# Two-layer conditioned transformer with hybrid attention and expert-choice feed-forward

A Trainium2 kernel in raw Bass, and a series of changes to it. Each change is traced through the code, then its result is given.

The kernel is written as one program per engine, and each program walks the layers in a Python loop. The sync engine streams weight units into the 12 slots of `ring`; `landed` counts 16 per load of a slot, and the tensor engine returns one `free` per unit it has used. In each layer the engines normalise and project blocks of 128 tokens, rotate queries and keys, run attention and a gated convolution, and route tokens to 16 experts. In the expert phase the pool engine gathers rows by indirect DMA and scatter-adds the results into `residual`, the tensor engine multiplies into PSUM banks, and the scalar and vector engines apply the gate. Stage semaphores, offset per layer by `Layer.base`, order the engines against each other, and `dlink`, `alink` and `plink` order an engine's instructions against its own earlier ones.

## The inputs

The reference program's inputs, by name, type and shape:

~~~text
x: float32 [1, 512, 1024]
c: float32 [1, 1024]
ctx: float32 [1, 256, 1024]
c_ctx: float32 [1024]
w_ada: float32 [2, 1024, 6144]
b_ada: float32 [2, 6144]
norm1: float32 [2, 1024]
norm2: float32 [2, 1024]
w_in: float32 [2, 1024, 2304]
w_out: float32 [2, 1024, 1024]
attn_sink: float32 [2, 8]
conv_w: float32 [2, 3, 256]
diff_lambda: float32 [2, 4, 32]
diff_subln: float32 [2, 64]
router: float32 [2, 1024, 16]
w_gate: float32 [2, 16, 1024, 1024]
w_up: float32 [2, 16, 1024, 1024]
w_down: float32 [2, 16, 1024, 1024]
norm_final: float32 [1024]
~~~

## The kernel

This version passes the check below. Parts that the changes do not touch are left out, as marked.

~~~python
import math
from contextlib import ExitStack
import numpy as np
import concourse.bass as bass
from concourse import mybir
F32 = mybir.dt.float32
F32R = mybir.dt.float32r
BF16 = mybir.dt.bfloat16
U32 = mybir.dt.uint32
ALU = mybir.AluOpType
ACT = mybir.ActivationFunctionType
AX_X = mybir.AxisListType.X
P = 128
GRID_W = 64
ROPE_THETA = 10000.0
EPS = 1e-6
MASKED = -1e30
RING = 12
SLOT = 2048
HEAD = 64
DIFF = 32
CAPACITY_FACTOR = 2
CONV_W = 3
SMALL_LOADS = 10
# ... lines 25 to 39 left out
def build_program(nc, x, c, ctx, c_ctx, w_ada, b_ada, norm1, norm2, w_in, w_out, attn_sink, conv_w,
                  diff_lambda, diff_subln, router, w_gate, w_up, w_down, norm_final, rope, out):
    DEPTH, D, PROJ = w_in.shape
    SEQ, CTX = x.shape[1], ctx.shape[1]
    NX, NC = SEQ // P, CTX // P
    NB = NX + NC
    T = NB * P
    KD = D // P
    NE = router.shape[2]
    F = w_gate.shape[3]
    KF = F // P
    CAPX, CAPC = CAPACITY_FACTOR * SEQ // NE, CAPACITY_FACTOR * CTX // NE
    CAP = CAPX + CAPC
    HW = attn_sink.shape[1]
    NKV = HW // 4
    PAIRS = HW // 2
    HD = conv_w.shape[2] // (2 * DIFF)
    NG = 2 * HD
    assert (D, F, KD, NX, NC, NE, HW, HD, PROJ) == (1024, 1024, 8, 4, 2, 16, 8, 4, 2304)
    assert (CAPX, CAPC) == (64, 32)
    UNITS_E = 12
    es = ExitStack()
    def sb(name, shape, dt=F32):
        return es.enter_context(nc.sbuf_tensor(name, shape, dt))
    def sem(name):
        return es.enter_context(nc.semaphore(name))
    res = nc.dram_tensor("residual", (T, D), F32, kind="Internal").ap()
    xnd = nc.dram_tensor("normed_rows", (T, D), F32, kind="Internal").ap()
# ... lines 68 to 70 left out
    BIG = 7680
    def area(off, *dims):
        n = int(np.prod(dims))
        ap = arena[:, off:off + n]
        if len(dims) == 2:
            ap = ap.rearrange("p (a b) -> p a b", a=dims[0])
        return ap
    hT = area(0, 8, T)
    PT = [area(4 * T, 6, P), area(5 * T, 6, P)]
# ... lines 80 to 86 left out
    WK = BIG + 14592
# ... lines 88 to 93 left out
    PADX, PADC = SEQ + 2, CTX + 2
# ... lines 95 to 112 left out
    xs = [area(BIG + 5120 + 8 * CAP * n, 8, CAP) for n in range(2)]
    hTs = area(BIG + 5120 + 16 * CAP, 6, P)
    ident = sb("ident", [P, P])
    identb = sb("identb", [P, P], BF16)
    masks = sb("masks", [P, 2, P], BF16)
    halves = sb("halves", [P, P])
    sel = sb("sel", [48, NE])
    eps = sb("eps", [P, 1])
    packr = arena[0:62, 0:P]
    packb = arena[0:96, P:2 * P]
    pack = sb("pack", [P, 62])
    bcol = sb("bcol", [P, DEPTH, 48])
    cs = sb("cs", [P, KD, 2])
    modrow = sb("modrow", [2, 512])
    mod = sb("mod", [P, DEPTH, 48, 2])
    acol = sb("acol", [P, DEPTH, 2, KD, 2])
    sinkb = sb("sinkb", [P, DEPTH, HW])
    lamr = arena[:, 2 * P:2 * P + DEPTH * 4 * DIFF]
    lamp = sb("lamp", [P, DEPTH, 2, DIFF])
    lam2 = sb("lam2", [P, DEPTH, 2])
    nlam = sb("nlam", [P, DEPTH])
    sublc = sb("sublc", [P, DEPTH])
    stat = sb("stat", [P, 3, NB])
    smx = sb("smx", [P, 3, 8])
    rout = sb("rout", [P, DEPTH, KD, NE])
    aff = sb("aff", [P, NB, NE])
    affm = sb("affm", [P, 2, NB])
    aff48 = sb("aff48", [P, NX, 48])
    vals = sb("vals", [48, CAPX])
    idx = sb("idx", [48, CAPX], U32)
    vpad = sb("vpad", [48, P])
    ipad = sb("ipad", [48, P])
    hpad = sb("hpad", [48, P])
    gT = sb("gT", [P, 2, NE])
    iT = sb("iT", [CAP, NE], U32)
    jT = sb("jT", [P, 2, NE], U32)
    gcur = sb("gcur", [P, 2])
    gidx = sb("gidx", [CAP, 1], U32)
    sidx = sb("sidx", [P, 2], U32)
    perch = sb("perch", [1, 5, 2])
    psum = es.enter_context(nc.psum_tensor("psum", [P, 4096], F32))
    def bank(b, n=512, off=0):
        return psum[:, b * 512 + off:b * 512 + off + n]
    units = []
    where = {}
    def plan(key, srcs):
        where[key] = len(units)
        units.extend(srcs)
    def ada_units(l, g):
        v = w_ada[l].rearrange("(h k p) n -> h p k n", p=P, k=4)
        return [(v[h, :, :, g * 512:(g + 1) * 512], 4) for h in range(2)]
    def win_units(l):
        v = w_in[l].rearrange("(k p) n -> p k n", p=P)
        order = [0, 1, 2, 6, 7, 8, 3, 5, 4]
        return [(v[:, :, 256 * j:256 * j + 256], 8) for j in order]
    def wout_units(l):
        v = w_out[l].rearrange("(h k p) n -> h p k n", p=P, k=2)
        return [(v[h], 2) for h in range(4)]
    ADA_REST = [(0, g) for g in range(4, 12)] + [(l, g) for l in range(1, DEPTH) for g in range(12)]
# ... lines 172 to 181 left out
    landed = [sem(f"ring_landed{s}") for s in range(RING)]
    def slot(n, k):
        return ring[:, n % RING, :].rearrange("p (k m) -> p k m", k=k)
    def arrive(e, n):
        e.wait_ge(landed[n % RING], 16 * (n // RING + 1))
    s_const = sem("const_made")
    s_cload = sem("const_loaded")
    s_rout = sem("router_loaded")
    s_pack = sem("pack_transposed")
    s_packc = sem("pack_copied")
    s_cs = sem("silu_ready")
    s_row = sem("ada_row")
    s_adaT = sem("ada_transposed")
    s_col = sem("ada_col")
# ... lines 196 to 206 left out
    chains = {"d": 0, "a": 0, "p": 0}
    def dlink(e, ins):
        chains["d"] += 1
        ins.then_inc(dch, 1)
        e.wait_ge(dch, chains["d"])
    def alink(e, ins):
        chains["a"] += 1
        ins.then_inc(ach, 1)
        e.wait_ge(ach, chains["a"])
    def plink(e, ins):
        chains["p"] += 1
        ins.then_inc(pch, 1)
        e.wait_ge(pch, chains["p"])
    def nq(l):
        return NB if l < DEPTH - 1 else NX
# ... lines 222 to 246 left out
    ATT = [attention(l) for l in range(DEPTH)]
# ... lines 248 to 266 left out
    SIGNALS = [signals(l) for l in range(DEPTH)]
    stage_sem = {name: sem(name) for name in SIGNALS[0]}
    class Layer:
        def __init__(self, l):
            self.base = {name: sum(SIGNALS[j][name] for j in range(l)) for name in stage_sem}
        def __getitem__(self, name):
            return stage_sem[name]
        def __call__(self, name, value):
            return stage_sem[name], value + self.base[name]
    LS = [Layer(l) for l in range(DEPTH)]
# ... lines 277 to 279 left out
    ADA_AT = {1 + every * n: n for n in range(len(ADA_REST))}
    def mixc(k):
        return convo[:, k - 4, :] if k in (4, 5) else hT[:, k, :]
    def toks(b):
        return slice(b * P, (b + 1) * P)
    def stream(b):
        return 0 if b < NX else 1
    def lam_init(l):
        return 0.8 - 0.6 * math.exp(-0.3 * l)
    def done_a(l, t):
        return LS[l]("pa", t + 1) if t < NB - 1 else (free, where[("win", l)] + 3)
    def done_b(l, t):
        return LS[l]("pb", t + 1) if t < NB - 1 else (free, where[("win", l)] + 6)
    def done_c(l, j):
        return LS[l]("pc", j // 2 + 1) if j % 2 == 0 else (free, where[("win", l)] + 7 + j // 2)
    def done_o(l, t):
        return LS[l]("po", t + 1) if t < nq(l) - 1 else (free, where[("wout", l)] + 4)
    GATE0, UP, GATE, DOWN, DOWN_LAST = 0, 4, 8, 12, 8
    PAIR_LOOPS = (NE - 2) // 2
    def unit_no(l, e, m):
        return e * UNITS_E + (where[("exp", l)] + m)
    def body_experts(eng):
        yield 0, 0
        with eng.Fori(0, PAIR_LOOPS) as i:
            yield i * 2 + 1, 1
            yield i * 2 + 2, 0
    def column(t, e):
        return t[:, e:e + 1] if isinstance(e, int) else t[:, bass.ds(e, 1)]
    ada_order = [(0, g) for g in range(4)] + ADA_REST
    block = es.enter_context(nc.Block())
    @block.sync
    def _(sp):
        def load(n):
            if n >= RING:
                sp.wait_ge(free, n - RING + 1)
            src, k = units[n]
            sp.dma_start(slot(n, k), src).then_inc(landed[n % RING], 16)
        n = 0
        sp.wait_ge(s_cload, 16 * SMALL_LOADS)
        for l in range(DEPTH):
# ... lines 320 to 327 left out
            def load_matrix(which, expert, e, m0):
                for q in range(4):
                    m = base + m0 + q
                    sp.wait_ge(free, unit_no(l, e, m0 + q) + (1 - RING))
                    src = wv[which][expert, q] if isinstance(expert, int) else wv[which][bass.ds(expert, 1), q]
                    sp.dma_start(slot(m, 2), src).then_inc(landed[m % RING], 16)
            load_matrix(0, 0, 0, GATE0)
            for e, _ in body_experts(sp):
                load_matrix(1, e, e, UP)
                load_matrix(0, e + 1, e, GATE)
                load_matrix(2, e, e, DOWN)
            load_matrix(1, NE - 1, NE - 1, UP)
            load_matrix(2, NE - 1, NE - 1, DOWN_LAST)
            n = base + UNITS_E * NE
    @block.gpsimd
    def _(pool):
        pool.memset(ident[:], 0.0)
        pool.memset(identb[:], 0.0)
        pool.memset(masks[:], 0.0)
        pool.memset(sel[:], 0.0)
        pool.memset(eps[:], EPS)
        pool.memset(vpad[:], 0.0)
        pool.memset(hpad[:], 0.0)
        pool.memset(perch[:], 0.0)
        pool.memset(aff48[:], -1.0)
        plink(pool, pool.memset(ipad[:], 0.0))
        for t in (ident, identb):
            pool.affine_select(out=t[:], in_=t[:], compare_op=ALU.not_equal, fill=1.0, base=0,
                               pattern=[[-1, P]], channel_multiplier=1)
        pool.affine_select(out=masks[:, 0, :], in_=masks[:, 0, :], compare_op=ALU.is_ge, fill=MASKED, base=0,
                           pattern=[[1, P]], channel_multiplier=-1)
        pool.affine_select(out=masks[:, 1, :], in_=masks[:, 1, :], compare_op=ALU.is_ge, fill=MASKED, base=0,
                           pattern=[[-1, P]], channel_multiplier=1)
        plink(pool, pool.affine_select(out=sel[:], in_=sel[:], compare_op=ALU.not_equal, fill=1.0, base=0,
                                       pattern=[[-1, NE]], channel_multiplier=1))
        pool.affine_select(out=sel[:], in_=sel[:], compare_op=ALU.not_equal, fill=1.0, base=-32,
                           pattern=[[-1, NE]], channel_multiplier=1).then_inc(s_const, 1)
        for l in range(DEPTH):
            L = LS[l]
            def rows(b):
                if l == 0:
                    return x[0, toks(b), :] if b < NX else ctx[0, (b - NX) * P:(b - NX + 1) * P, :]
                return res[toks(b), :]
# ... lines 371 to 401 left out
            quarters_of = res.rearrange("t (j n) -> (t j) n", j=4)
            def gather():
                pool.indirect_dma_start(out=xg[0:n_tok, :], out_offset=None, in_=xnd,
                                        in_offset=bass.IndirectOffsetOnAxis(ap=gidx[0:n_tok, 0:1], axis=0)
                                        ).then_inc(L["gat"], 16)
            gather()
            pool.wait_ge(*L("gat", 16))
            pool.wait_ge(*L("xt", 1))
            plink(pool, pool.tensor_copy(gidx[0:n_tok, :], iT[0:n_tok, 1:2]))
            gather()
            pool.sem_inc(L["yf"], 1)
            def idle(n):
                return pool.tensor_tensor(perch[:, n, :], perch[:, 4, :], perch[:, 4, :], ALU.add)
            def add_latent():
                pool.indirect_dma_start(out=halves_of,
                                        out_offset=bass.IndirectOffsetOnAxis(ap=sidx[:, 0:1], axis=0),
                                        in_=yg[:, 0:512], in_offset=None, compute_op=ALU.add
                                        ).then_inc(L["sc"], 16)
            def add_context():
                pool.indirect_dma_start(out=quarters_of,
                                        out_offset=bass.IndirectOffsetOnAxis(ap=sidx[:, 1:2], axis=0),
                                        in_=yg[:, 512:768], in_offset=None, compute_op=ALU.add
                                        ).then_inc(L["sk"], 16)
            both = l < DEPTH - 1
            gi_e = 3 if both else 2
            with pool.Fori(0, NE - 2) as e:
# ... lines 428 to 430 left out
                pool.wait_ge(*L("gi", e * gi_e + 1))
                idle(0)
                gather()
                pool.wait_ge(*L("yg", e + 1))
                pool.tensor_copy(sidx[:, 0:1], jT[:, 0, bass.ds(e, 1)]).then_inc(L["gi"], 1)
                if both:
                    pool.tensor_copy(sidx[:, 1:2], jT[:, 1, bass.ds(e, 1)]).then_inc(L["gi"], 1)
                pool.wait_ge(*L("gi", e * gi_e + gi_e))
                idle(1)
                add_latent()
                if both:
                    add_context()
                    pool.wait_ge(*L("sk", e * 16 + 16))
                    idle(3)
                pool.wait_ge(*L("sc", e * 16 + 16))
                idle(2).then_inc(L["yf"], 1)
            for e in (NE - 2, NE - 1):
                pool.wait_ge(*L("yg", e + 1))
                plink(pool, pool.tensor_copy(sidx[:], jT[:, :, e]))
                add_latent()
                if both:
                    add_context()
                    pool.wait_ge(*L("sk", e * 16 + 16))
                pool.wait_ge(*L("sc", e * 16 + 16))
                idle(2).then_inc(L["yf"], 1)
        pool.wait_ge(*LS[DEPTH - 1]("sc", 16 * NE))
        pool.dma_start(g1row[0], norm_final.rearrange("(a n) -> a n", a=1).broadcast_to([P, D])).then_inc(s_nf, 16)
# ... lines 458 to 467 left out
    def _(act):
# ... lines 469 to 471 left out
                 (packr[32:48, :], norm2.rearrange("l (k p) -> (l k) p", p=P)),
                 (packr[48:60, :], conv_w.rearrange("l j (k p) -> (l j k) p", p=P)),
                 (packr[60:62, 0:64], diff_subln), (packr[60:62, 64:128], diff_subln),
                 (packb, b_ada.rearrange("l (k p) -> (l k) p", p=P)),
                 (sinkb[:].rearrange("p l h -> p (l h)"),
                  attn_sink.rearrange("(a l) h -> a (l h)", a=1).broadcast_to([P, DEPTH * HW])),
                 (lamr, diff_lambda.rearrange("(a l) j d -> a (l j d)", a=1).broadcast_to([P, DEPTH * 4 * DIFF]))]
        assert len(loads) == SMALL_LOADS
        for o, i in loads:
            act.dma_start(o, i).then_inc(s_cload, 16)
        for l in range(DEPTH):
            act.dma_start(rout[:, l], router[l].rearrange("(k p) e -> p k e", p=P)).then_inc(s_rout, 16)
        act.wait_ge(s_packc, 1)
        act.activation(cs[:].rearrange("p k s -> p s k"), pack[:, 0:16].rearrange("p (s k) -> p s k", s=2),
                       ACT.Silu).then_inc(s_cs, 1)
        act.wait_ge(s_lamx, 1)
        act.activation(lam2[:], lam2[:], ACT.Exp).then_inc(s_lam, 1)
        act.wait_ge(s_const, 1)
        for l in range(DEPTH):
            L = LS[l]
            for i in range(NB + 2):
                if i < NB:
                    t, s = i, stream(i)
                    act.wait_ge(*L(f"nx{t % 3}", 16 * (t // 3 + 1)))
                    alink(act, act.activation(n_j, n_x[t % 3], ACT.Square, accum_out=stat[:, 0, t:t + 1]))
                    act.activation(stat[:, 1, t:t + 1], stat[:, 0, t:t + 1], ACT.Sqrt, bias=eps[:], scale=1.0 / D
# ... lines 498 to 500 left out
                    for k in range(4, 8):
                        ins = act.activation(hT[:, k, toks(t)], bank(1, P, (k - 4) * P), ACT.Identity,
                                             bias=mod[:, l, k, s:s + 1], scale=acol[:, l, 0, k, s:s + 1])
                    ins.then_inc(L["ha"], 1)
                if 1 <= i <= NB:
# ... lines 506 to 577 left out
            for i in range(nq(l) + 1):
# ... lines 579 to 587 left out
                if i >= 1:
# ... lines 589 to 592 left out
                    for k in range(4, 8):
                        ins = act.activation(o_h[t % 2][:, k, :], bank(5, P, (k - 4) * P), ACT.Identity,
                                             bias=mod[:, l, 24 + k, s:s + 1], scale=acol[:, l, 1, k, s:s + 1])
                    ins.then_inc(L["oa"], 1)
                if i < nq(l):
# ... lines 598 to 603 left out
            def silu(e, units_done):
                act.wait_ge(free, units_done)
                act.activation(sg[:, 0:n_col], psum[:, 1024:1024 + n_col], ACT.Silu).then_inc(L["silu"], 1)
            for e, _ in body_experts(act):
                silu(e, unit_no(l, e, UP) if isinstance(e, int) and e == 0
                     else unit_no(l, e, GATE + 4 - UNITS_E))
# ... lines 610 to 616 left out
    def _(pe):
        mm, tr = pe.matmul, pe.transpose
        pe.wait_ge(s_const, 1)
        pe.wait_ge(s_cload, 16 * SMALL_LOADS)
        tr(bank(0, 62), packr, ident[0:62, 0:62])
        tr(bank(1, 96), packb, ident[0:96, 0:96]).then_inc(s_pack, 1)
        pe.wait_ge(s_cs, 1)
        def ada_mm(gi):
            l, g = ada_order[gi]
            if gi:
                pe.wait_ge(s_col, gi)
            n = where[("ada", l, g)]
            for k in range(KD):
                if k % 4 == 0:
                    arrive(pe, n + k // 4)
                ins = mm(psum[0:2, 7 * 512:], cs[:, k, :], slot(n + k // 4, 4)[:, k % 4, :], start=k == 0,
                         stop=k == KD - 1)
                if k % 4 == 3:
                    ins.then_inc(free, 1)
        def ada_tr(gi):
            pe.wait_ge(s_row, gi + 1)
            for j in range(4):
                ins = tr(bank(7, 2, 2 * j), modrow[:, j * P:(j + 1) * P], ident[0:2, 0:2])
            ins.then_inc(s_adaT, 1)
        for gi in range(4):
            ada_mm(gi)
            ada_tr(gi)
        for l in range(DEPTH):
            L = LS[l]
            last = l == DEPTH - 1
            win = where[("win", l)]
            for i in range(NB + 2):
                if i < NB:
                    t = i
                    pe.wait_ge(*L("xn", t + 1))
                    if t >= 1:
                        pe.wait_ge(*L("hd", t))
                        pe.wait_ge(*L("ha", t))
                    for k in range(KD):
                        ins = tr(bank(k // 4, P, (k % 4) * P), n_n[t % 2][:, k * P:(k + 1) * P], ident[:])
                    ins.then_inc(L["nt"], 1)
                if 1 <= i <= NB:
# ... lines 659 to 666 left out
                    for j in range(3):
# ... lines 668 to 671 left out
                        dst = bank(2 + t % 2, 256, 256 * j) if j < 2 else bank(4 + t % 2, 256)
                        for k in range(KD):
                            ins = mm(dst, hT[:, k, toks(t)], slot(win + j, 8)[:, k, :], start=k == 0, stop=k == KD - 1)
                        if t == (NX if last and j < 2 else NB) - 1:
                            ins.then_inc(free, 1)
                        elif j == 2:
                            ins.then_inc(L["pa"], 1)
                if i >= 2:
# ... lines 680 to 687 left out
                    if t < nq(l):
                        for a in range(4):
                            tr(bank(6, P, a * P), rq[t % 2][:, a * P:(a + 1) * P], ident[:])
                    tr(bank(7, P), rk[t % 2], ident[:]).then_inc(L["ta"], 1)
            for i in range(NB + 1):
                if i < NB:
# ... lines 694 to 834 left out
            for i in range(nq(l) + 2):
# ... lines 836 to 860 left out
                if i >= 2:
# ... lines 862 to 864 left out
                    for k in range(KD):
                        ins = mm(bank(6, NE, t * NE), o_h[t % 2][:, k, :], rout[:, l, k, :], start=k == 0, stop=k == KD - 1)
                    ins.then_inc(L["lg"], 1)
            NR = NE if last else 48
            pe.wait_ge(*L("aff", 1))
            for b in range(NX):
                ins = tr(psum[0:NR, 3584 + b * P:3584 + (b + 1) * P], aff48[:, b, 0:NR], ident[:])
            ins.then_inc(L["aT"], 1)
            pe.wait_ge(*L("pad", 1))
            mm(bank(7, NE), vpad[0:NE, :], sel[0:NE, :], start=True, stop=True)
            mm(bank(7, NE, NE), hpad[0:NE, :], sel[0:NE, :], start=True, stop=True)
            if not last:
                mm(bank(6, NE), vpad[32:48, :], sel[32:48, :], start=True, stop=True)
                mm(bank(6, NE, NE), hpad[32:48, :], sel[32:48, :], start=True, stop=True)
            mm(psum[0:CAP, 3584 + 2 * NE:3584 + 3 * NE], ipad[0:NR, 0:CAP], sel[0:NR, :], start=True, stop=True
               ).then_inc(L["rows"], 1)
            pe.wait_ge(*L("ri", 1))
            base = where[("exp", l)]
            def turn_rows(e):
                pe.wait_ge(*L("gat", e * 16 + 16))
                for k in range(KD):
                    ins = tr(bank(0, CAP, k * P), xg[0:CAP, k * P:(k + 1) * P], ident[0:CAP, 0:CAP])
                ins.then_inc(L["xt"], 1)
            def product(e, m0, b, lhs, lhs_c, between=None):
                for q in range(4):
                    if q == 2 and between:
                        between(e)
                    m = base + m0 + q
                    pe.wait_ge(landed[m % RING], e * 16 + 16 * (m // RING + 1))
                    for kk in range(2):
                        k = 2 * q + kk
                        w = slot(m, 2)[:, kk, :]
                        if last:
                            for n in range(2):
                                ins = mm(psum[64 * n:64 * n + 64, b * 512:(b + 1) * 512], lhs(k),
                                         w[:, n * 512:(n + 1) * 512], start=k == 0, stop=k == KD - 1)
                        else:
                            for n in range(2):
                                for g in range(2):
                                    r0 = 64 * n + 32 * g
                                    ins = mm(psum[r0:r0 + 32, b * 512:(b + 1) * 512], lhs(k)[:, 32 * g:32 * g + 32],
                                             w[:, n * 512:(n + 1) * 512], start=k == 0, stop=k == KD - 1)
                            for j in range(4):
                                ins = mm(psum[32 * j:32 * j + 32, (b + 1) * 512:(b + 1) * 512 + 256], lhs_c(k),
                                         w[:, j * 256:(j + 1) * 256], start=k == 0, stop=k == KD - 1)
                    ins.then_inc(free, 1)
            def turn_gated(e):
                pe.wait_ge(*L("he", e + 1))
                for f in range(4 if last else 6):
                    ins = tr(bank(0, P, f * P), hrow[:, f * P:(f + 1) * P], ident[:])
                ins.then_inc(L["th"], 1)
            def latent_in(par):
                return lambda k: xs[par][:, k, 0:CAPX]
            def context_in(par):
                return lambda k: xs[par][:, k, CAPX:CAP]
            def latent_mid(k):
                return hTs[:, k % 4, 64 * (k // 4):64 * (k // 4) + 64]
            def context_mid(k):
                return hTs[:, 4 + k % 2, 32 * (k // 2):32 * (k // 2) + 32]
            turn_rows(0)
            pe.wait_ge(*L("xs", 1))
            product(0, GATE0, 2, latent_in(0), context_in(0))
            for e, par in body_experts(pe):
                turn_rows(e + 1)
                product(e, UP, 4, latent_in(par), context_in(par))
                pe.wait_ge(*L("xs", e + 2))
                pe.wait_ge(*L("silu", e + 1))
                product(e, GATE, 2, latent_in(1 - par), context_in(1 - par), turn_gated)
                pe.wait_ge(*L("hs", e + 1))
                product(e, DOWN, 6, latent_mid, context_mid)
            e = NE - 1
            product(e, UP, 4, latent_in(1), context_in(1))
            turn_gated(e)
            pe.wait_ge(*L("hs", e + 1))
            product(e, DOWN_LAST, 6, latent_mid, context_mid)
    @block.vector
    def _(dve):
        tt, ts, stt = dve.tensor_tensor, dve.tensor_scalar, dve.scalar_tensor_tensor
        dlink(dve, dve.memset(halves[:], 0.0))
        for h in (0, 64):
            dve.memset(halves[h:h + 64, h:h + 64], 1.0 / HEAD)
        dve.wait_ge(s_pack, 1)
        dve.tensor_copy(bcol[:].rearrange("p l k -> p (l k)"), bank(1, 96))
        dlink(dve, dve.tensor_copy(pack[:], bank(0, 62)))
        for l in range(DEPTH):
            ts(sublc[:, l:l + 1], pack[:, 60 + l:61 + l], 1.0 - lam_init(l), None, ALU.mult)
        lv = lamr.rearrange("p (a two d) -> p a two d", two=2, d=DIFF)
        dlink(dve, tt(lamp[:].rearrange("p l j d -> p (l j) d"), lv[:, :, 0, :], lv[:, :, 1, :], ALU.mult))
        dve.sem_inc(s_packc, 1)
        dve.tensor_reduce(lam2[:].rearrange("p l j -> p (l j)"), lamp[:].rearrange("p l j d -> p (l j) d"),
                          axis=AX_X, op=ALU.add).then_inc(s_lamx, 1)
        dve.wait_ge(s_lam, 1)
        for l in range(DEPTH):
            stt(nlam[:, l:l + 1], lam2[:, l, 1:2], lam_init(l), lam2[:, l, 0:1], ALU.subtract, ALU.subtract)
        def ada_row(gi):
            l, g = ada_order[gi]
            if gi:
                dve.wait_ge(s_adaT, gi)
            dve.wait_ge(free, where[("ada", l, g)] + 2)
            dve.tensor_copy(modrow[:], psum[0:2, 7 * 512:]).then_inc(s_row, 1)
        def ada_col(gi):
            l, g = ada_order[gi]
            dve.wait_ge(s_adaT, gi + 1)
            tt(mod[:, l, 4 * g:4 * g + 4, :], bank(7, 8).rearrange("p (j s) -> p j s", s=2),
               bcol[:, l, 4 * g:4 * g + 4].unsqueeze(2).broadcast_to([P, 4, 2]), ALU.add).then_inc(s_col, 1)
            if g in (3, 9):
                which = 0 if g == 3 else 1
                dve.wait_ge(s_col, gi + 1)
                c0 = 8 if g == 3 else 32
                n0 = 16 + 16 * which + 8 * l
                stt(acol[:, l, which], mod[:, l, c0:c0 + 8, :], 1.0,
                    pack[:, n0:n0 + 8].unsqueeze(2).broadcast_to([P, 8, 2]), ALU.add, ALU.mult).then_inc(s_acol, 1)
        for gi in range(4):
            ada_row(gi)
            ada_col(gi)
        dve.wait_ge(s_acol, 1)
        def swap_sin(src, n, dim, tab, tmp):
            h = dim // 4
            S = tab[:, dim:2 * dim]
            s4 = src.rearrange("p (g ax half i) -> p g ax half i", ax=2, half=2, i=h)
            t4 = tmp.rearrange("p (g ax half i) -> p g ax half i", ax=2, half=2, i=h)
            S4 = S.rearrange("p (ax half i) -> p ax half i", ax=2, half=2)
            for w in range(2):
                tt(t4[:, :, :, w, :], s4[:, :, :, 1 - w, :],
                   S4[:, :, w, :].unsqueeze(1).broadcast_to([P, n, 2, h]), ALU.mult)
            return tab[:, 0:dim]
        for l in range(DEPTH):
            L = LS[l]
            last = l == DEPTH - 1
            dve.wait_ge(*L("tab", 16))
            for i in range(NB + 2):
                if i < NB:
                    t, s = i, stream(i)
                    dve.wait_ge(*L("rt", t + 1))
                    dlink(dve, dve.reciprocal(stat[:, 2, t:t + 1], stat[:, 1, t:t + 1]))
                    if t >= 2:
                        dve.wait_ge(*L("nt", t - 1))
                    ts(n_n[t % 2], n_x[t % 3], stat[:, 2, t:t + 1], None, ALU.mult).then_inc(L["xn"], 1)
                    dve.wait_ge(*L("nt", t + 1))
                    for k in range(4):
                        ins = ts(hT[:, k, toks(t)], bank(0, P, k * P), acol[:, l, 0, k, s:s + 1], mod[:, l, k, s:s + 1],
                                 ALU.mult, ALU.add)
                    ins.then_inc(L["hd"], 1)
                if 1 <= i <= NB and i - 1 < NX:
# ... lines 1009 to 1013 left out
                    C = swap_sin(bank(2 + t % 2), HW, HEAD, tab, rtmp)
                    q_out = rq[t % 2].rearrange("p (a s d) -> p s a d", s=2, d=HEAD)
                    dlink(dve, tt(q_out, bank(2 + t % 2).rearrange("p (s a d) -> p s a d", s=2, d=HEAD),
                                  C.unsqueeze(1).unsqueeze(1).broadcast_to([P, 2, 4, HEAD]), ALU.mult))
                    dlink(dve, tt(q_out, q_out, rtmp.rearrange("p (s a d) -> p s a d", s=2, d=HEAD), ALU.add))
                    dve.wait_ge(*L("kvc", t + 1))
                    swap_sin(kraw, NKV, HEAD, tab, rtmp[:, 0:P])
                    k_out = rk[t % 2].rearrange("p (a d) -> p a d", d=HEAD)
                    dlink(dve, tt(k_out, kraw.rearrange("p (a d) -> p a d", d=HEAD),
                                  C.unsqueeze(1).broadcast_to([P, NKV, HEAD]), ALU.mult))
                    tt(rk[t % 2], rk[t % 2], rtmp[:, 0:P], ALU.add).then_inc(L["rope"], 1)
                if i >= 2:
                    t = i - 2
                    dve.wait_ge(*L("kz", 1))
                    dve.wait_ge(*L("ta", t + 1))
                    dve.tensor_copy(kTp[0:64, 0, toks(t)], psum[0:64, 3584:3712])
                    dve.tensor_copy(kTp[64:128, 1, toks(t)], psum[64:128, 3584:3712]).then_inc(L["ke"], 1)
            for i in range(NB + 1):
                if i < NX:
# ... lines 1033 to 1039 left out
                    C = swap_sin(bank(2 + t % 2), 16, DIFF, ropet[:, t, 2 * HEAD:], rtmp)
                    dlink(dve, tt(rq[t % 2].rearrange("p (g d) -> p g d", d=DIFF),
                                  bank(2 + t % 2).rearrange("p (g d) -> p g d", d=DIFF),
                                  C.unsqueeze(1).broadcast_to([P, 16, DIFF]), ALU.mult))
                    tt(rq[t % 2], rq[t % 2], rtmp, ALU.add).then_inc(L["ropeb"], 1)
                if i >= 1:
                    t = i - 1
# ... lines 1047 to 1054 left out
            W = SEQ if last else PADX + PADC - 2
            for cc in range(2):
# ... lines 1057 to 1061 left out
                r = upad[:, cc, 1:1 + SEQ]
                tt(r, r, bank(2 + cc), ALU.mult).then_inc(L["cuc"], 1)
            dve.wait_ge(*L("cuc", 2))
            for cc in range(2):
# ... lines 1066 to 1070 left out
                if not last:
                    tt(convo[:, cc, SEQ:T], ytmp[:, PADX:PADX + CTX], bank(4 + cc, CTX), ALU.mult)
                tt(convo[:, cc, 0:SEQ], ytmp[:, 0:SEQ], bank(2 + cc), ALU.mult).then_inc(L["cy"], 1)
                dve.wait_ge(*L("cy", cc + 1))
            items, us = ATT[l]
            for i in range(len(us) + 3):
# ... lines 1077 to 1080 left out
                if 1 <= i <= len(us):
# ... lines 1082 to 1088 left out
                    else:
                        dlink(dve, tt(r, r, nlam[:, l:l + 1], ALU.mult))
                        p0 = prob[(j - 1) % 4][:, 0:w]
                        stt(p0, prob[j % 4][:, 0:w], r, p0, ALU.mult, ALU.add).then_inc(L["scaled"], 1)
                if 2 <= i < len(us) + 2 and us[i - 2].item.last == i - 2 and len(us[i - 2].item.blocks) > 4:
                    it = us[i - 2].item
# ... lines 1095 to 1118 left out
            n_col = 512 if last else 768
            dve.tensor_copy(g2row[:, 0:n_col], psum[:, 2048:2048 + n_col]).then_inc(L["gxe"], 1)
            for i in range(nq(l) + 1):
                if i < nq(l):
# ... lines 1123 to 1125 left out
                    dlink(dve, tt(o_t, bank(2 * (t % 2), D), g1row[stream(t)], ALU.mult))
                    tt(o_x[t % 3], o_x[t % 3], o_t, ALU.add).then_inc(L["x1"], 1)
                    dve.wait_ge(*L("ort", t + 1))
                    dve.reciprocal(stat[:, 2, t:t + 1], stat[:, 1, t:t + 1]).then_inc(L["orc"], 1)
# ... lines 1130 to 1143 left out
            def per_block(col):
                return affm[:, col, 0:nb].unsqueeze(2).broadcast_to([P, nb, NE])
            dve.wait_ge(*L("lg", nb))
            dlink(dve, dve.tensor_reduce(affm[:, 0, 0:nb], lgt, axis=AX_X, op=ALU.max))
            tt(av, lgt, per_block(0), ALU.subtract).then_inc(L["asub"], 1)
            dve.wait_ge(*L("aexp", 1))
            dlink(dve, dve.tensor_reduce(affm[:, 0, 0:nb], av, axis=AX_X, op=ALU.add))
# ... lines 1151 to 1156 left out
            NR = NE if last else 48
# ... lines 1158 to 1176 left out
            for s in range(n_set):
                dve.tensor_copy(gT[:, s, :], bank(7 - s, NE))
                dve.tensor_copy(jT[:, s, :], bank(7 - s, NE, NE))
            dve.tensor_copy(iT[:, 0:NE], psum[0:CAP, 3584 + 2 * NE:3584 + 3 * NE]).then_inc(L["ri"], 1)
            dve.wait_ge(*L("ri", 1))
            parts = [(0, 0, CAPX)] if last else [(0, 0, CAPX), (1, CAPX, CAP)]
            turned = psum[:, 0:1024].rearrange("p (k m) -> p k m", k=8)
            def rows_in(e, par):
                dve.wait_ge(*L("xt", e + 1))
                for s, a, b in parts:
                    ins = tt(xs[par][:, :, a:b], turned[:, :, a:b],
                             acol[:, l, 1, :, s:s + 1].broadcast_to([P, 8, b - a]), ALU.mult)
                ins.then_inc(L["xm"], 1)
                dve.wait_ge(*L("xm", e + 1))
                for s, a, b in parts:
                    ins = tt(xs[par][:, :, a:b], xs[par][:, :, a:b],
                             mod[:, l, 24:32, s:s + 1].broadcast_to([P, 8, b - a]), ALU.add)
                ins.then_inc(L["xs"], 1)
            def gated(e, units_done):
                dve.wait_ge(free, units_done)
                dve.wait_ge(*L("silu", e + 1))
                tt(hrow[:, 0:n_col], psum[:, 2048:2048 + n_col], sg[:, 0:n_col], ALU.mult).then_inc(L["he"], 1)
            def hidden_out(e):
                dve.wait_ge(*L("th", e + 1))
                dve.tensor_copy(hTs[:, 0:n_col // P, :], psum[:, 0:n_col].rearrange("p (f m) -> p f m", m=P)
                                ).then_inc(L["hs"], 1)
            def rows_out(e, units_done):
                dve.wait_ge(*L("yf", e + 1))
                dve.tensor_copy(gcur[:, 0:n_set], gT[:, 0:n_set, e] if isinstance(e, int)
                                else gT[:, 0:n_set, bass.ds(e, 1)]).then_inc(L["gc"], 1)
                dve.wait_ge(*L("gc", e + 1))
                dve.wait_ge(free, units_done)
                ins = stt(yg[:, 0:512], bank(6), gcur[:, 0:1], g2row[:, 0:512], ALU.mult, ALU.mult)
                if not last:
                    ins = stt(yg[:, 512:768], bank(7, 256), gcur[:, 1:2], g2row[:, 512:768], ALU.mult, ALU.mult)
                ins.then_inc(L["yg"], 1)
# ... lines 1213 to 1231 left out
_INS = ["x", "c", "ctx", "c_ctx", "w_ada", "b_ada", "norm1", "norm2", "w_in", "w_out", "attn_sink", "conv_w",
        "diff_lambda", "diff_subln", "router", "w_gate", "w_up", "w_down", "norm_final"]
def kernel(**inputs):
# ... lines 1235 to 1240 left out
    args = [nc.dram_tensor(n, a.shape, mybir.dt.from_np(a.dtype), kind="ExternalInput").ap()
            for n, a in arrays.items()]
    args.append(nc.dram_tensor("out_y", shape, F32, kind="ExternalOutput").ap())
# ... lines 1244 to 1247 left out
~~~

## The check

Each version is built for the chip and then run in the instruction-level simulator with its race detector on. The run must end, and the outputs must be finite and agree with the reference within bounds. A version can fail by a data race (a PSUM bank conflict among them), a semaphore race, a deadlock, NaN or inf, wrong values, a read of memory that it has not written, or a refusal by the build. The simulator fills memory that was never written with NaN and refuses most reads of bytes that still belong to an earlier tile.

## Change 1, to the kernel above

This one passes the check and is taken as given; a later change starts from it.

~~~diff
--- before.py
+++ after.py
@@ -298,8 +298,12 @@
     PAIR_LOOPS = (NE - 2) // 2
     def unit_no(l, e, m):
         return e * UNITS_E + (where[("exp", l)] + m)
-    def body_experts(eng):
+    def body_experts(eng, written_out=False):
         yield 0, 0
+        if written_out:
+            for e in range(1, NE - 1):
+                yield e, e % 2
+            return
         with eng.Fori(0, PAIR_LOOPS) as i:
             yield i * 2 + 1, 1
             yield i * 2 + 2, 0
~~~

## Change 2, to the kernel above

~~~diff
--- before.py
+++ after.py
@@ -149,7 +149,7 @@
     gcur = sb("gcur", [P, 2])
     gidx = sb("gidx", [CAP, 1], U32)
     sidx = sb("sidx", [P, 2], U32)
-    perch = sb("perch", [1, 5, 2])
+    perch = sb("perch", [1, 4, 2])
     psum = es.enter_context(nc.psum_tensor("psum", [P, 4096], F32))
     def bank(b, n=512, off=0):
         return psum[:, b * 512 + off:b * 512 + off + n]
@@ -411,7 +411,7 @@
             gather()
             pool.sem_inc(L["yf"], 1)
             def idle(n):
-                return pool.tensor_tensor(perch[:, n, :], perch[:, 4, :], perch[:, 4, :], ALU.add)
+                return pool.tensor_tensor(perch[:, n, :], perch[:, 3, :], perch[:, 3, :], ALU.add)
             def add_latent():
                 pool.indirect_dma_start(out=halves_of,
                                         out_offset=bass.IndirectOffsetOnAxis(ap=sidx[:, 0:1], axis=0),
@@ -441,7 +441,7 @@
                 if both:
                     add_context()
                     pool.wait_ge(*L("sk", e * 16 + 16))
-                    idle(3)
+                    idle(1)
                 pool.wait_ge(*L("sc", e * 16 + 16))
                 idle(2).then_inc(L["yf"], 1)
             for e in (NE - 2, NE - 1):
~~~

`perch` shrinks to four rows, `idle` reads row 3 instead of row 4, and the call after the `sk` wait becomes `idle(1)`. Two things are to be checked: whether the two `idle(1)` writes to `perch[:, 1, :]` in one loop iteration are ordered by a wait between them, and whether `perch[:, 3, :]` is written only by the `memset` and never by an `idle`.

In layer 0 `both` is true. One pass of the pool's loop waits for `gi` to reach `e * gi_e + gi_e` and issues `idle(1)`, which writes the two elements of `perch[:, 1, :]`. Then come `add_latent()`, `add_context()`, `pool.wait_ge(*L("sk", e * 16 + 16))` and the second `idle(1)`, which writes the same two elements.

The first `idle(1)` has no `then_inc`, and the `gi` counts come from `tensor_copy` instructions ahead of it. The 16 on `sk` are posted by the DMA of `add_context`, and they report that its data has landed, not that the earlier `tensor_tensor` has finished. In "GPSIMD Engine Reference" the Trainium skill lets completion gate only what waits on the instruction's semaphore. The second write to row 1 is therefore unordered against the first, already at e = 0.

The destinations are now rows 0, 1, 1 and 2. Row 3 lies inside the four rows and is written by the `memset` alone, so that place holds. Both writes to row 1 store 0.0 + 0.0, so a chip would keep the same value; the detector's rule is what breaks.

Verdict: it fails with a data race.

Result: the version failed with a data race.

~~~text
RaceCondition: Single-core race (core 0)
WRITE(perch) without proper synchronization with prior op WRITE(perch) which is Pool instruction #59, but this WRITE is only synchronized with Pool instructions through #58.
Prior Instruction I-763 :  PL TensorTensor wait:S[gi]>=R[Pool_tmp_760] out=[dt.float32@perch_set+2:[[8, 1], [1, 2]]] in=[dt.float32@perch_set+6:[[8, 1], [1, 2]], dt.float32@perch_set+6:[[8, 1], [1, 2]]] op=AluOpType.add 
Current Instruction I-773 :  PL TensorTensor wait:S[sk]>=R[Pool_tmp_770] out=[dt.float32@perch_set+2:[[8, 1], [1, 2]]] in=[dt.float32@perch_set+6:[[8, 1], [1, 2]], dt.float32@perch_set+6:[[8, 1], [1, 2]]] op=AluOpType.add 
~~~

## Change 3, on top of change 1

~~~diff
--- before.py
+++ after.py
@@ -122,8 +122,9 @@
     packb = arena[0:96, P:2 * P]
     pack = sb("pack", [P, 62])
     bcol = sb("bcol", [P, DEPTH, 48])
-    cs = sb("cs", [P, KD, 2])
-    modrow = sb("modrow", [2, 512])
+    cs = sb("cs", [P, KD, 32])
+    modrow = sb("modrow", [P, 512])
+    modsum = sb("modsum", [P, 4, 2])
     mod = sb("mod", [P, DEPTH, 48, 2])
     acol = sb("acol", [P, DEPTH, 2, KD, 2])
     sinkb = sb("sinkb", [P, DEPTH, HW])
@@ -350,6 +351,7 @@
         pool.memset(masks[:], 0.0)
         pool.memset(sel[:], 0.0)
         pool.memset(eps[:], EPS)
+        pool.memset(cs[:], 0.0)
         pool.memset(vpad[:], 0.0)
         pool.memset(hpad[:], 0.0)
         pool.memset(perch[:], 0.0)
@@ -485,8 +487,9 @@
             act.dma_start(o, i).then_inc(s_cload, 16)
         for l in range(DEPTH):
             act.dma_start(rout[:, l], router[l].rearrange("(k p) e -> p k e", p=P)).then_inc(s_rout, 16)
+        act.wait_ge(s_const, 1)
         act.wait_ge(s_packc, 1)
-        act.activation(cs[:].rearrange("p k s -> p s k"), pack[:, 0:16].rearrange("p (s k) -> p s k", s=2),
+        act.activation(cs[:, :, 0:2].rearrange("p k s -> p s k"), pack[:, 0:16].rearrange("p (s k) -> p s k", s=2),
                        ACT.Silu).then_inc(s_cs, 1)
         act.wait_ge(s_lamx, 1)
         act.activation(lam2[:], lam2[:], ACT.Exp).then_inc(s_lam, 1)
@@ -633,14 +636,15 @@
             for k in range(KD):
                 if k % 4 == 0:
                     arrive(pe, n + k // 4)
-                ins = mm(psum[0:2, 7 * 512:], cs[:, k, :], slot(n + k // 4, 4)[:, k % 4, :], start=k == 0,
-                         stop=k == KD - 1)
+                j = k % 4
+                ins = mm(psum[32 * j:32 * j + 32, 7 * 512:], cs[:, k, :], slot(n + k // 4, 4)[:, j, :], start=k < 4,
+                         stop=k >= 4)
                 if k % 4 == 3:
                     ins.then_inc(free, 1)
         def ada_tr(gi):
             pe.wait_ge(s_row, gi + 1)
             for j in range(4):
-                ins = tr(bank(7, 2, 2 * j), modrow[:, j * P:(j + 1) * P], ident[0:2, 0:2])
+                ins = tr(bank(7, P, j * P), modrow[:, j * P:(j + 1) * P], ident[:])
             ins.then_inc(s_adaT, 1)
         for gi in range(4):
             ada_mm(gi)
@@ -965,11 +969,13 @@
             if gi:
                 dve.wait_ge(s_adaT, gi)
             dve.wait_ge(free, where[("ada", l, g)] + 2)
-            dve.tensor_copy(modrow[:], psum[0:2, 7 * 512:]).then_inc(s_row, 1)
+            dve.tensor_copy(modrow[:], psum[:, 7 * 512:]).then_inc(s_row, 1)
         def ada_col(gi):
             l, g = ada_order[gi]
             dve.wait_ge(s_adaT, gi + 1)
-            tt(mod[:, l, 4 * g:4 * g + 4, :], bank(7, 8).rearrange("p (j s) -> p j s", s=2),
+            parts = bank(7).rearrange("p (c j m) -> p c m j", c=4, j=4)
+            dlink(dve, dve.tensor_reduce(modsum[:], parts[:, :, 0:2, :], axis=AX_X, op=ALU.add))
+            tt(mod[:, l, 4 * g:4 * g + 4, :], modsum[:],
                bcol[:, l, 4 * g:4 * g + 4].unsqueeze(2).broadcast_to([P, 4, 2]), ALU.add).then_inc(s_col, 1)
             if g in (3, 9):
                 which = 0 if g == 3 else 1
~~~

The adaptation product is split over four 32-partition groups of bank 7, with `cs` padded to 32 columns and the partial sums transposed and reduced into `modsum`. Two things are to be checked: whether the pool's `memset` of `cs` finishes before the Silu writes its two columns, and whether each group's sum starts afresh, survives the other groups' `start` flags and enters `modsum` exactly once.

`pool.memset(cs[:], 0.0)` stands ahead of the `plink` on `ipad`, and `s_const` is raised by the last `affine_select` on `sel`. Each pool core works in order and completion needs all eight, so `s_const` at 1 covers the `memset`. The scalar engine waits for it before the Silu writes columns 0 and 1; columns 2 to 31 stay 0.0.

Group j writes partitions 32j to 32j + 31 of bank 7, first with k = j under `start=k < 4`, then with k = j + 4. By "PSUM — Partial Sum Buffer" of the Trainium skill, a start clears the bits of its bank only in the quadrants written. The four starts thus touch four separate quadrants, and k = 4 to 7 accumulate.

`modrow` takes all 128 rows after `free` has counted both units. The transposes put element 128c + i of row 32j + m at partition i, column 128c + 32j + m. `parts[:, :, 0:2, :]` is reduced over j, so each of the four partial sums enters `modsum` once. The next `ada_mm` waits on `s_col`, raised behind the `dlink` on that reduce.

Verdict: it passes the check.

Result: the version passed the check.

## Change 4, to the kernel above

~~~diff
--- before.py
+++ after.py
@@ -441,7 +441,7 @@
                 if both:
                     add_context()
                     pool.wait_ge(*L("sk", e * 16 + 16))
-                    idle(3)
+                    idle(1)
                 pool.wait_ge(*L("sc", e * 16 + 16))
                 idle(2).then_inc(L["yf"], 1)
             for e in (NE - 2, NE - 1):
~~~

Inside the pool's expert loop, the call after the `sk` wait becomes `idle(1)` instead of `idle(3)`, so `perch[:, 3, :]` is no longer written there. Two things are to be checked: whether `perch[:, 4, :]`, the source of every `idle`, stays as the `memset` left it, and whether the second write to `perch[:, 1, :]` in an iteration is ordered by a wait after the first.

`perch` has rows 0 to 4, and `pool.memset(perch[:], 0.0)` sets them all. The `plink` on the `memset` of `ipad` makes the pool wait for a later instruction, and so for this one. The `idle` calls now name rows 0, 1, 1 and 2 as destinations, so row 4, the source of each, keeps its 0.0.

In layer 0 `both` is true. In one pass the first `idle(1)` follows the wait on `gi`, whose counts come from `tensor_copy` instructions ahead of it. The second follows `add_latent()`, `add_context()` and `pool.wait_ge(*L("sk", e * 16 + 16))`. Both write `perch[:, 1, :]`.

No `then_inc` is attached to the first `idle(1)`, and no `plink` encloses it. `sk` is posted by the DMA of `add_context`, so its 16 say nothing about that `tensor_tensor`. Being issued earlier on the pool's queue is not being complete. At e = 0 the second write to row 1 therefore meets a first write that no wait covers. Both store 0.0 + 0.0, so a chip would end with the same row; it is the detector's rule that the pair violates.

Verdict: it fails with a data race.

Result: the version failed with a data race.

~~~text
RaceCondition: Single-core race (core 0)
WRITE(perch) without proper synchronization with prior op WRITE(perch) which is Pool instruction #59, but this WRITE is only synchronized with Pool instructions through #58.
Prior Instruction I-763 :  PL TensorTensor wait:S[gi]>=R[Pool_tmp_760] out=[dt.float32@perch_set+2:[[10, 1], [1, 2]]] in=[dt.float32@perch_set+8:[[10, 1], [1, 2]], dt.float32@perch_set+8:[[10, 1], [1, 2]]] op=AluOpType.add 
Current Instruction I-773 :  PL TensorTensor wait:S[sk]>=R[Pool_tmp_770] out=[dt.float32@perch_set+2:[[10, 1], [1, 2]]] in=[dt.float32@perch_set+8:[[10, 1], [1, 2]], dt.float32@perch_set+8:[[10, 1], [1, 2]]] op=AluOpType.add 
~~~

## Change 5, on top of change 3

~~~diff
--- before.py
+++ after.py
@@ -932,7 +932,7 @@
             turn_rows(0)
             pe.wait_ge(*L("xs", 1))
             product(0, GATE0, 2, latent_in(0), context_in(0))
-            for e, par in body_experts(pe):
+            for e, par in body_experts(pe, written_out=not last):
                 turn_rows(e + 1)
                 product(e, UP, 4, latent_in(par), context_in(par))
                 pe.wait_ge(*L("xs", e + 2))
~~~

In every layer but the last, the tensor engine's expert loop is written out in Python, while the other engines keep `Fori`. Two things are to be checked: whether the written-out pairs of expert and `par` match those of `Fori` in order and number, and whether the waits on `landed`, `xs`, `silu` and `hs` with integer `e` ask for the counts that the looping engines produce.

With `written_out` true the generator yields (0, 0) and then `e, e % 2` for e from 1 to NE - 2 = 14. `Fori` runs PAIR_LOOPS = 7 trips, each yielding `i * 2 + 1, 1` and `i * 2 + 2, 0`, which are the same 14 experts with odd ones on 1 and even ones on 0. Both forms give 15 pairs in one order, and the first gate product of expert 0 and the last two products of expert 15 stay outside the loop.

UNITS_E and RING are both 12, so each turn of the loop uses each slot once and adds 16 to each `landed`. `product` asks for `e * 16 + 16 * (m // RING + 1)`, the count after the load that the sync engine posts as unit 12e + m into slot `m % RING`. In the other direction the tensor engine still returns 4 + 15 * 12 + 8 = 192 counts on `free`, 12 per expert.

`rows_in`, `silu` and `hidden_out` each raise their semaphore once per expert. The waits for `xs` at e + 2, `silu` at e + 1 and `hs` at e + 1 then name expert e + 1's rows, expert e's gate and expert e's hidden rows, whether e is an integer or a register.

Verdict: it passes the check.

Result: the version passed the check.

## Change 6, to the kernel above

~~~diff
--- before.py
+++ after.py
@@ -149,7 +149,7 @@
     gcur = sb("gcur", [P, 2])
     gidx = sb("gidx", [CAP, 1], U32)
     sidx = sb("sidx", [P, 2], U32)
-    perch = sb("perch", [1, 5, 2])
+    perch = sb("perch", [1, 4, 2])
     psum = es.enter_context(nc.psum_tensor("psum", [P, 4096], F32))
     def bank(b, n=512, off=0):
         return psum[:, b * 512 + off:b * 512 + off + n]
@@ -411,7 +411,7 @@
             gather()
             pool.sem_inc(L["yf"], 1)
             def idle(n):
-                return pool.tensor_tensor(perch[:, n, :], perch[:, 4, :], perch[:, 4, :], ALU.add)
+                return pool.tensor_tensor(perch[:, n, :], perch[:, 3, :], perch[:, 3, :], ALU.add)
             def add_latent():
                 pool.indirect_dma_start(out=halves_of,
                                         out_offset=bass.IndirectOffsetOnAxis(ap=sidx[:, 0:1], axis=0),
~~~

`perch` shrinks from five rows to four, and `idle` reads row 3 instead of row 4, with the calls to `idle` unchanged. Two things are to be checked: whether the write of `idle(3)` to `perch[:, 3, :]` is separated by a wait from the other `idle` instructions that read that row, and whether every row index used with `perch` lies inside the four rows that the `memset` fills.

In layer 0 `both` is true, so one pass of the pool's loop issues `idle(0)`, `idle(1)`, `idle(3)` and `idle(2)`. Each reads `perch[:, 3, :]` twice, and `idle(3)` also writes it. Behind that write comes `pool.wait_ge(*L("sc", e * 16 + 16))` and then `idle(2)`, which reads the row.

`sc` is raised by the DMA of `add_latent`, issued before `idle(3)`, so its 16 can be complete while `idle(3)` is not. `idle(3)` has neither a `then_inc` nor a `plink`. The newest pool compute instruction known to be finished is the `tensor_copy` into `sidx[:, 1:2]`, through the wait on `gi`. At e = 0 the read of row 3 by `idle(2)` is unordered against the write by `idle(3)`.

The row indices used are 0, 1, 2 and 3, all inside `[1, 4, 2]`, and `pool.memset(perch[:], 0.0)` fills the four rows ahead of the `plink` on `ipad`. No index leaves the buffer and no row is read unset. Since `idle(3)` writes 0.0 + 0.0 over 0.0, a chip would read the same value; the fault is against the race detector.

Verdict: it fails with a data race.

Result: the version failed with a data race.

~~~text
RaceCondition: Single-core race (core 0)
READ(perch) without proper synchronization with prior op WRITE(perch) which is Pool instruction #62, but this READ is only synchronized with Pool instructions through #58.
Prior Instruction I-773 :  PL TensorTensor wait:S[sk]>=R[Pool_tmp_770] out=[dt.float32@perch_set+6:[[8, 1], [1, 2]]] in=[dt.float32@perch_set+6:[[8, 1], [1, 2]], dt.float32@perch_set+6:[[8, 1], [1, 2]]] op=AluOpType.add 
Current Instruction I-775 :  PL TensorTensor wait:S[sc]>=R[Pool_tmp_770] out=[dt.float32@perch_set+4:[[8, 1], [1, 2]]] in=[dt.float32@perch_set+6:[[8, 1], [1, 2]], dt.float32@perch_set+6:[[8, 1], [1, 2]]] op=AluOpType.add  update:S[yf]++1
~~~

## Change 7, to the kernel above

~~~diff
--- before.py
+++ after.py
@@ -346,6 +346,7 @@
         pool.memset(masks[:], 0.0)
         pool.memset(sel[:], 0.0)
         pool.memset(eps[:], EPS)
+        pool.memset(cs[:], 0.0)
         pool.memset(vpad[:], 0.0)
         pool.memset(hpad[:], 0.0)
         pool.memset(perch[:], 0.0)
~~~

The pool engine now also clears `cs` to zero, among the constants it sets at the start. Two things are to be checked: whether the increment of `s_const` comes only after the `memset` of `cs` has finished, and whether the Silu's write to `cs`, which waits directly on `s_packc` alone, is ordered after that `memset` through `s_const`, `s_pack` and `s_packc`.

The new `memset` stands ahead of `plink(pool, pool.memset(ipad[:], 0.0))`, where the pool waits until the `ipad` instruction is complete. Each Q7 core takes pool instructions in order, and an instruction completes when all eight cores have reported, so the clearing of `cs` is finished before the first `affine_select`. `s_const` is raised later still, by the second `affine_select` on `sel`.

The tensor engine's first wait is `pe.wait_ge(s_const, 1)`. Its two opening transposes come behind that, and the second raises `s_pack`. The vector engine waits for `s_pack` at 1, copies `pack` under `dlink`, and only then executes `dve.sem_inc(s_packc, 1)`. The scalar engine waits for `s_packc` at 1 before the Silu. The Silu's write to `cs` therefore follows the `memset` through all three semaphores.

That write covers 8 by 2 = 16 elements per partition, the whole of `cs`, so none of the zeros remains. `ada_mm` reads `cs[:, k, :]` after `pe.wait_ge(s_cs, 1)`, which the Silu raises, and finds the same values as the kernel without the `memset`.

Verdict: it passes the check.

Result: the version passed the check.
